# A change to a kernel

A Trainium2 kernel in Tile. Each change is traced through the code before it is run; then its result is given, and at the end why.

## The inputs

From the reference program:

~~~python
D_MODEL = 2048
BATCH = 1
SEQ = 256
DEPTH = 1
HEAD_DIM = 128
NORM_EPS = 1e-6
SB_HEADS = 8
SB_WIDTH = SB_HEADS * HEAD_DIM
SB_BLOCK = 128
CONV_WIDTH = 1024
CONV_KERNEL = 31
SGU_WIDTH = 1024
SGU_GROUPS = 8
SGU_CHUNK = 128
DIL_PATTERNS = ((128, 1), (512, 4), (2048, 16))
DIL_NGROUPS = 3
DIL_SLOTS = 8
DIL_WIDTH = DIL_SLOTS * HEAD_DIM
DIL_BLOCK = 128
N_BRANCH = 4
BRANCH_WIDTH = 1024
IN_SIZES = (SB_WIDTH, SB_WIDTH, SB_WIDTH, SB_WIDTH,
            CONV_WIDTH, CONV_WIDTH, CONV_WIDTH,
            SGU_WIDTH, SGU_WIDTH, SGU_WIDTH,
            DIL_NGROUPS * DIL_WIDTH, DIL_NGROUPS * DIL_WIDTH,
            DIL_WIDTH, DIL_WIDTH)
IN_WIDTH = 18432
kernel_name = "hybrid_sb_conv_sgu_dilated_block"
_first_inputs = setup_inputs
_narrow_inputs = setup_inputs
~~~

The reference program's inputs, by name, type and shape:

~~~text
x: float32 [1, 256, 2048]
norm_g: float32 [1, 2048]
w_in: float32 [1, 2048, 18432]
conv_w: float32 [1, 31, 1024]
conv_b: float32 [1, 1024]
conv_ln_g: float32 [1, 1024]
conv_ln_b: float32 [1, 1024]
sgu_ln_g: float32 [1, 1024]
sgu_ln_b: float32 [1, 1024]
sgu_w: float32 [1, 8, 128, 128]
sgu_b: float32 [1, 8, 128]
w_branch: float32 [1, 4, 1024, 2048]
w_gate: float32 [1, 2048, 8192]
b_gate: float32 [1, 8192]
w_out: float32 [1, 2048, 2048]
final_g: float32 [2048]
~~~

## The kernel

This version passes the check below.

~~~python
from contextlib import ExitStack
import numpy as np
import concourse.bass as bass
import concourse.tile as tile
from concourse import mybir
from concourse._compat import with_exitstack
F32 = mybir.dt.float32
F32R = mybir.dt.float32r
AF = mybir.ActivationFunctionType
ALU = mybir.AluOpType
AX = mybir.AxisListType
P = 128
S = 256
D = 2048
KD = D // P
BW = 1024
KB = BW // P
NH = 8
TAPS = 31
EPS = 1e-6
SCALE = 128 ** -0.5
NEG = -1.0e30
Y_AHEAD = 2
LOAD_AHEAD = 5
ADD_AHEAD = 3
SPLIT_AHEAD = 2
OFF = dict(a_q=0, a_k=1024, a_v=2048, a_g=3072, b_a=4096, b_b=5120, b_g=6144,
           c_u=7168, c_v=8192, c_g=9216, d_q=10240, d_k=13312, d_v=16384, d_g=17408)
BRANCH = dict(a=0, b=1, c=2, d=3)
def weight_plan():
    plan = []
    for n in ("b_a", "b_b", "b_g", "a_q", "a_k", "a_g", "c_u", "c_g", "d_g", "d_q", "d_k"):
        plan += [("in", OFF[n] // P + i) for i in range(24 if n in ("d_q", "d_k") else 8)]
    for n in ("d_v", "a_v", "c_v"):
        plan += [("inN", OFF[n] // 512 + c, q) for c in range(2) for q in range(4)]
    plan += [("gateN", g, q) for g in range(16) for q in range(4)]
    plan += [("brN", b, c, q) for b in range(4) for c in range(4) for q in range(2)]
    plan += [("out", c, q) for c in range(4) for q in range(4)]
    return plan
C_ID, C_ONE, C_SEL, C_NEGM, C_TRI = 0, 128, 256, 272, 656
C_K = 272
C_N = 784
V_NG, V_CW, V_CB, V_LG, V_LB = 0, 16, 264, 272, 280
V_N = 288
@with_exitstack
def hybrid_block(ctx: ExitStack, tc, w, x, xT, vec, bg, bgb, cst, dmask, sgu_wT, sgu_lg, sgu_lb, sgu_b, final_g, out):
    nc = tc.nc
    V, A, T = nc.vector, nc.scalar, nc.tensor
    cp = ctx.enter_context(tc.tile_pool(name="cst", bufs=1))
    big = ctx.enter_context(tc.tile_pool(name="big", bufs=1))
    s_p = ctx.enter_context(tc.tile_pool(name="s", bufs=4))
    ph_p = ctx.enter_context(tc.tile_pool(name="ph", bufs=2))
    v_p = ctx.enter_context(tc.tile_pool(name="v", bufs=1))
    st_p = ctx.enter_context(tc.tile_pool(name="st", bufs=6))
    hi_p = ctx.enter_context(tc.tile_pool(name="hi", bufs=3))
    lo_p = ctx.enter_context(tc.tile_pool(name="lo", bufs=3))
    ev_p = ctx.enter_context(tc.tile_pool(name="ev", bufs=2))
    qk_p = ctx.enter_context(tc.tile_pool(name="qk", bufs=4))
    so_p = ctx.enter_context(tc.tile_pool(name="so", bufs=5))
    sm2_p = ctx.enter_context(tc.tile_pool(name="ml", bufs=2))
    sm_p = ctx.enter_context(tc.tile_pool(name="sm", bufs=2))
    dr_p = ctx.enter_context(tc.tile_pool(name="dr", bufs=1, space=bass.MemoryType.DRAM))
    ps_x = ctx.enter_context(tc.tile_pool(name="psx", bufs=2, space=bass.MemoryType.PSUM))
    ps_n = ctx.enter_context(tc.tile_pool(name="psn", bufs=2, space=bass.MemoryType.PSUM))
    ps_t = ctx.enter_context(tc.tile_pool(name="pst", bufs=2, space=bass.MemoryType.PSUM))
    ps_s = ctx.enter_context(tc.tile_pool(name="pss", bufs=2, space=bass.MemoryType.PSUM))
    ctx.enter_context(tc.manual_schedule(engines={mybir.EngineType.PE, mybir.EngineType.Activation, mybir.EngineType.DVE, mybir.EngineType.SP}))
    index = {e: n for n, e in enumerate(weight_plan())}
    used = set()
    def split(hi, lo, src):
        A.activation(hi, src, AF.Copy)
        V.tensor_sub(lo, src, hi.bitcast(F32))
    def new_hi():
        return hi_p.tile([P, 2048], F32R, tag="hi", name="hi")
    def new_lo():
        return lo_p.tile([P, 2048], F32R, tag="lo", name="lo")
    def load(expect):
        used.add(expect)
        st = st_p.tile([P, 2048], F32, tag="st", name="st")
        nc.sync.dma_start(st[:], w[index[expect]])
        return st
    class Job:
        def __init__(self, src, mm, plus=None, post=None, keep=None, split=None, prev=None, size=1.0):
            self.src, self.mm, self.plus, self.post, self.keep, self.split = src, mm, plus, post, keep, split
            self.prev, self.size, self.cut = prev, size, False
        def do_load(self):
            src = self.src
            self.st = None if src is None else src() if callable(src) else load(src)
            self.other = load(self.plus) if self.plus is not None else None
            if self.keep is not None:
                self.keep(self.st)
        def do_add(self):
            if self.other is not None:
                if self.prev is not None and not self.prev.cut:
                    self.prev.do_lo()
                V.tensor_add(self.st[:], self.st[:], self.other[:])
        def do_hi(self):
            if self.split is None:
                self.hl = new_hi()[:], new_lo()[:]
                A.activation(self.hl[0], self.st[:], AF.Copy)
        def do_lo(self):
            if self.split is not None:
                if not self.cut:
                    self.hl = self.split(self.st)
            elif not self.cut:
                V.tensor_sub(self.hl[1], self.st[:], self.hl[0].bitcast(F32))
            self.cut = True
    prog, queue, calls = [], [], {}
    now, mains = [0], [0]
    def later(n, fn):
        t, left = now[0], n
        while left > 0 and t + 1 < len(prog):
            t += 1
            left -= prog[t].size
        calls.setdefault(max(t, now[0] + 1), []).append(fn)
    def when(ready, fn):
        if ready():
            fn()
        else:
            later(0.5, lambda: when(ready, fn))
    def step(n=1):
        for _ in range(min(n, len(queue))):
            prog.append(queue.pop(0))
    def put(job):
        prog.append(job)
        mains[0] += 1
        if mains[0] % 2 == 0 or mains[0] % 12 == 1:
            step()
    def run():
        n = len(prog)
        stages = ((LOAD_AHEAD, "do_load"), (SPLIT_AHEAD, "do_hi"), (ADD_AHEAD, "do_add"), (SPLIT_AHEAD, "do_lo"))
        begun = [0] * len(stages)
        while now[0] < n:
            t = now[0]
            for k, (ahead, name) in enumerate(stages):
                while begun[k] < min(n, t + ahead + 1):
                    getattr(prog[begun[k]], name)()
                    begun[k] += 1
            job = prog[t]
            job.mm(*job.hl)
            if job.post is not None:
                job.post()
            for fn in calls.pop(t, ()):
                fn()
            now[0] += 1
        while calls:
            for fn in calls.pop(now[0], ()):
                fn()
            now[0] += 1
    vec_sb = cp.tile([P, V_N], F32, name="vec_sb")
    nc.scalar.dma_start(vec_sb[:, 0:V_CW], vec[:, 0:V_CW])
    cst_sb = cp.tile([P, C_K], F32, name="cst_sb")
    warm = sm_p.tile([P, 2], F32, tag="rc", bufs=1, name="warm")
    nc.gpsimd.memset(warm[:], 1.0)
    A.activation(warm[:], warm[:], AF.Copy)
    ident = cst_sb[:, C_ID:C_ID + P]
    ones = cst_sb[:, C_ONE:C_ONE + P]
    def phase(name, dtype=F32):
        return ph_p.tile([P, 2048], dtype, tag="ph", name=name)
    def rsqrt(dst, src, n, shape):
        w = shape[1]
        sc = (so_p.tile([P, 2, w], F32, tag="so", name="rs") if w == S else
              ev_p.tile([P, 2, w], F32, tag=f"rs{w}", bufs=1, name="rs"))
        vp, sq = sc[:, 0, :], sc[:, 1, :]
        V.tensor_scalar(vp, src, 1.0 / n, EPS, op0=ALU.mult, op1=ALU.add)
        A.activation(sq, vp, AF.Sqrt)
        V.reciprocal(dst, sq)
        if shape[1] == 1:
            V.scalar_tensor_tensor(sq, dst, vp, dst, op0=ALU.mult, op1=ALU.mult)
        else:
            V.tensor_mul(sq, dst, dst)
            V.tensor_mul(sq, sq, vp)
        V.tensor_scalar(sq, sq, -0.5, 1.5, op0=ALU.mult, op1=ALU.add)
        V.tensor_mul(dst, dst, sq)
    xt = [phase(f"xt{i}")[:].rearrange("p (k t) -> p k t", k=KB) for i in range(2)]
    xuh = [s_p.tile([P, KB, S], F32R, tag="s", name=f"xuh{i}") for i in range(2)]
    xul = [s_p.tile([P, KB, S], F32R, tag="s", name=f"xul{i}") for i in range(2)]
    xhl = big.tile([P, KD, 2 * S], F32R, tag="xhl", name="xhl")
    rstd = sm_p.tile([P, S], F32, tag="mean", bufs=1, name="rstd")
    rstd_n = cp.tile([P, 2], F32, name="rstd_n")
    def load_x(k, n):
        nc.sync.dma_start(xt[k // 8][:, k % 8:k % 8 + n, :], xT[:, k:k + n, :])
    def norm_g(k):
        return vec_sb[:, V_NG + k:V_NG + k + 1]
    def split_x(k):
        h, l = xuh[k // 8][:, k % 8, :], xul[k // 8][:, k % 8, :]
        A.activation(h, xt[k // 8][:, k % 8, :], AF.Copy, scale=norm_g(k))
        V.scalar_tensor_tensor(l, xt[k // 8][:, k % 8, :], norm_g(k), h.bitcast(F32), op0=ALU.mult, op1=ALU.subtract)
    def h_squares():
        box["red"], rd2 = (so_p.tile([P, 2, S], F32, tag="so", name=n) for n in ("red", "rd2"))
        red = box["red"]
        for q in range(4):
            part = st_p.tile([P, 4, S], F32, tag="st", name="xsq")[:]
            A.activation(part, xt[q // 2][:, 4 * (q % 2):4 * (q % 2) + 4, :], AF.Square)
            V.tensor_reduce((red if q < 2 else rd2)[:, q % 2, :], part.rearrange("p k t -> p t k"),
                            axis=AX.X, op=ALU.add)
        V.tensor_add(red[:], red[:], rd2[:])
    def h_rms():
        red = box["red"]
        pst = ps_s.tile([P, 512], F32, tag="s", name="pst")
        T.matmul(pst[:, :S], ones, red[:, 0, :], start=True, stop=False)
        T.matmul(pst[:, :S], ones, red[:, 1, :], start=False, stop=True)
        rsqrt(rstd[:], pst[:, :S], float(D), [P, S])
    def h_split(q):
        for k in range(4 * q, 4 * q + 4):
            xk = xt[k // 8][:, k % 8, :]
            V.scalar_tensor_tensor(xk, xk, norm_g(k), rstd[:], op0=ALU.mult, op1=ALU.mult)
        ks = slice(4 * q, 4 * q + 4)
        split(xhl[:, ks, 0:S], xhl[:, ks, S:2 * S], xt[q // 2][:, 4 * (q % 2):4 * (q % 2) + 4, :])
    def h_rstd():
        psn = ps_s.tile([P, 512], F32, tag="s", name="psn")
        for b in range(2):
            T.matmul(psn[:, b:b + 1], rstd[0:1, b * P:(b + 1) * P], ones[0:1, 0:1], start=True, stop=True)
        V.tensor_copy(rstd_n[:], psn[:, 0:2])
    box = {}
    def mm_t(ps, weights, rhs):
        hi, lo = weights
        for k in range(KD):
            o = k * P
            def full(start, stop):
                T.matmul(ps[:], hi[:, o:o + P], rhs[:, k, :], start=start, stop=stop)
            def half():
                T.matmul(ps[:, 0:S], lo[:, o:o + P], rhs[:, k, 0:S], start=False, stop=False)
            if k < KD - 1:
                full(k == 0, False)
                half()
            else:
                half()
                full(False, True)
    def ft(name, i):
        return ("in", OFF[name] // P + i)
    def proj_t(e0, e1, hook, funcs=(None, None)):
        box = {}
        def mm(j):
            def fn(hi, lo):
                if j == 0:
                    box["dst"] = qk_p.tile([P, 2, S], F32, tag="qk", name="dst")
                box["ps"] = ps_t.tile([P, 512], F32, tag="t", name="ps")
                mm_t(box["ps"], (hi, lo), xhl)
            return fn
        def post(j):
            def fn():
                dst, ps = box["dst"], box["ps"]
                bt = ev_p.tile([P, S], F32, tag="bt", name="bt")
                A.activation(bt[:], ps[:, S:2 * S], AF.Copy)
                V.tensor_add(dst[:, j, :], ps[:, 0:S], bt[:])
                if funcs[j] is not None:
                    later(1, lambda: A.activation(dst[:, j, :], dst[:, j, :], funcs[j]))
                if j:
                    hook(dst)
            return fn
        for j, e in enumerate((e0, e1)):
            put(Job(e, mm(j), post=post(j)))
    def mm_n(ps, weights, k0, lh, first, last, tbs=(0, 1)):
        hi, lo = weights
        for kk in range(4):
            o = kk * 512
            for tb in tbs:
                st = first and kk == 0
                sp = last and kk == 3
                T.matmul(ps[tb][:], lh(k0 + kk, 0, tb), hi[:, o:o + 512], start=st, stop=False)
                T.matmul(ps[tb][:], lh(k0 + kk, 0, tb), lo[:, o:o + 512], start=False, stop=False)
                T.matmul(ps[tb][:], lh(k0 + kk, 1, tb), hi[:, o:o + 512], start=False, stop=sp)
    def n_banks(i, name):
        pool, tag = ((ps_n, "n"), (ps_t, "t"))[i % 2]
        return [pool.tile([P, 512], F32, tag=tag, name=name) for _ in range(2)]
    def x_lh(k, part, tb):
        return xhl[:, k, part * S + tb * P:part * S + (tb + 1) * P]
    def xu_lh(k, part, tb):
        return (xul if part else xuh)[k // 8][:, k % 8, tb * P:(tb + 1) * P]
    def first_job(q, expect, mm):
        def src():
            used.add(expect)
            st = st_p.tile([P, 2048], F32, tag="st", name="st")
            pieces = (4, 2, 1, 1)[q]
            n = 2048 // pieces
            for c in range(pieces):
                nc.sync.dma_start(st[:, c * n:(c + 1) * n], w[index[expect]][:, c * n:(c + 1) * n])
                if q == 0 and c < 2:
                    load_x(2 * c, 2)
                if q == 1:
                    load_x(4 + 4 * c, 4)
                if q == 2:
                    load_x(12, 4)
            return st
        def cut(st):
            n = 512 if q == 0 else 1024
            hi, lo = new_hi()[:], new_lo()[:]
            for o in range(0, 2048, n):
                for k in range(n // 512):
                    split_x(4 * q + o // 512 + k)
                split(hi[:, o:o + n], lo[:, o:o + n], st[:, o:o + n])
            return hi, lo
        return Job(src, mm, split=cut)
    sx = {}
    def make_sx():
        def pair(name):
            t = st_p.tile([P, 2, KB, P], F32, tag="st", name=name)
            return t[:, 0], t[:, 1]
        def quarter(q, k0, t0):
            V.tensor_add(q, xhl[:, k0:k0 + KB, t0:t0 + P].bitcast(F32), xhl[:, k0:k0 + KB, S + t0:S + t0 + P].bitcast(F32))
        def put(name, src):
            t = s_p.tile([P, 2, KB, P], F32R, tag="s", name=name)
            split(t[:, 0], t[:, 1], src)
            sx[name] = t
        def s1():
            a21, a22 = box["a21"], box["s1"] = pair("a2")
            quarter(a21, 0, P)
            quarter(a22, KB, P)
            V.tensor_sub(a22, a21, a22)
            put("s1", a22)
        def s2():
            a11, _ = box["a11"], box["a12"] = pair("a1")
            quarter(a11, 0, 0)
            V.tensor_sub(box["s1"], box["s1"], a11)
            put("s2", box["s1"])
        def s3():
            V.tensor_sub(box["a11"], box["a11"], box["a21"])
            put("s3", box["a11"])
        def n4():
            quarter(box["a12"], KB, 0)
            V.tensor_add(box["a12"], box["a12"], box["s1"])
            put("n4", box["a12"])
        for i, fn in enumerate((s1, s2, n4, s3)):
            later(i + 1, fn)
    def x_part(name):
        if name in ("a11", "a12", "a22"):
            k0, t0 = (0 if name == "a11" else KB), (P if name == "a22" else 0)
            return lambda k, part: xhl[:, k0 + k, part * S + t0:part * S + t0 + P]
        return lambda k, part: sx[name][:, part, k, :]
    def group(expect, sink, bias=None):
        box, ts, bs = {}, {}, {}
        def tile_of(c, h, j):
            return expect(c, 2 * h + j)
        def keep(name):
            t = box[name[1]] = so_p.tile([P, 512], F32, tag="so", name=name[1])
            A.activation(t[:], box[name[0]][:], AF.Copy)
        def done(tb, c, op, a, b, t):
            if op is not None:
                op(box[t][:], box[a][:], box[b][:])
            sink(tb, c, box[t], op is not None)
        def half(acc, name, j, src, plus=None, first=False, post=None, keep=None, prev=None):
            def mm(hi, lo):
                lh = x_part(name)
                if first and j == 0:
                    pool, tag = (ps_x, "x") if acc == "X" else (ps_n, "n")
                    ps = box[acc] = pool.tile([P, 512], F32, tag=tag, name=acc)
                    if bias is not None and acc != "Y":
                        r = bias + (8 if acc == "Z" else 0)
                        T.matmul(ps[:], sel[:, r:r + 1].to_broadcast([P, P]), bgr[:], start=True, stop=False)
                ps = box[acc]
                fresh = first and j == 0 and (bias is None or acc == "Y")
                for kk in range(4):
                    k, o = 4 * j + kk, kk * 512
                    for i, (part, w_) in enumerate(((0, hi), (0, lo), (1, hi))):
                        T.matmul(ps[:], lh(k, part), w_[:, o:o + 512], start=fresh and kk == i == 0,
                                 stop=j == 1 and kk == 3 and i == 2, skip_group_check=not first)
            return Job(src, mm, plus=plus, post=post if j else None, keep=keep, prev=prev, size=0.5)
        def held(j):
            return lambda: ts[j]
        V_ = V
        p1 = [half("X", "a11", j, tile_of(0, 0, j), first=True, keep=lambda st, j=j: ts.__setitem__(j, st),
                   post=lambda: keep(("X", "p1"))) for j in range(2)]
        p2 = [half("Y", "a12", j, tile_of(0, 1, j), first=True,
                   post=lambda: done(0, 0, V_.tensor_add, "Y", "p1", "p1")) for j in range(2)]
        p5 = [half("Z", "s1", j, held(j), plus=tile_of(1, 0, j), first=True, prev=p1[j],
                   post=lambda: keep(("Z", "p5"))) for j in range(2)]
        p6 = [half("X", "s2", j, held(j), plus=tile_of(1, 1, j), prev=p5[j],
                   post=lambda: keep(("X", "u2"))) for j in range(2)]
        p3 = [half("Z", "n4", j, tile_of(1, 1, j),
                   post=lambda: done(0, 1, V_.tensor_sub, "Z", "u2", "u2")) for j in range(2)]
        p7 = [half("X", "s3", j, tile_of(1, 0, j), plus=tile_of(1, 1, j),
                   post=lambda: done(1, 1, V_.tensor_sub, "p5", "X", "p5")) for j in range(2)]
        p4 = [half("X", "a22", j, held(j), plus=tile_of(0, 1, j), prev=p6[j],
                   post=lambda: done(1, 0, None, "X", "X", "X")) for j in range(2)]
        return p1 + p2 + p5 + p6 + p3 + p7 + p4
    g_dr = dr_p.tile([4, 2, P, D], F32, name="g_dr")
    y_dr = {b: dr_p.tile([P, KB, S], F32, name=f"y_dr_{b}") for b in BRANCH}
    m_dr = dr_p.tile([2, P, D], F32, name="m_dr")
    bgr = cp.tile([P, 512], F32R, name="bgr")
    sel = cp.tile([P, 16], F32R, name="sel")
    def gate_bias_load():
        b0, b1 = box["b0"], box["b1"] = [so_p.tile([P, 512], F32, tag="so", name=f"b{i}") for i in range(2)]
        nc.gpsimd.dma_start(b0[:], bg[0])
        nc.gpsimd.dma_start(b1[:], bg[1])
    def gate_bias():
        b0, b1 = box["b0"], box["b1"]
        V.tensor_add(b0[:], b0[:], b1[:])
        A.activation(sel[:], cst_sb[:, C_SEL:C_SEL + 16], AF.Copy)
        A.activation(bgr[:], b0[:], AF.Copy)
        V.tensor_sub(bgr[32:64, :], b0[32:64, :], bgr[32:64, :].bitcast(F32))
    def gate_group(b, cc):
        bi = BRANCH[b]
        def sink(tb, c, t, in_sbuf):
            def fn():
                g = t if in_sbuf else so_p.tile([P, 512], F32, tag="so", name="g")
                A.activation(g[:], t[:], AF.Sigmoid)
                o = (2 * cc + c) * 512
                nc.scalar.dma_start(g_dr[bi, tb, :, o:o + 512], g[:])
                stored.add((b, 2 * cc + c, tb))
            later(1, fn)
        return group(lambda c, q: ("gateN", bi * 4 + 2 * cc + c, q), sink, bias=bi * 2 + cc)
    def gate_plain(b, c):
        bi, acc = BRANCH[b], {}
        def fetch():
            acc["b"] = v_p.tile([P, 512], F32, tag="v", name="bgb")
            o = c * 512
            nc.gpsimd.dma_start(acc["b"][:], bgb[bi, :, o:o + 512].to_broadcast([P, 512]))
        def mm(q):
            def fn(hi, lo):
                if q == 1:
                    fetch()
                if q == 0:
                    acc["ps"] = n_banks(1, "psg")
                mm_n(acc["ps"], (hi, lo), 4 * q, x_lh, q == 0, q == 3)
            return fn
        def out_g():
            for tb in range(2):
                g = so_p.tile([P, 512], F32, tag="so", name="g")
                V.tensor_add(g[:], acc["ps"][tb][:], acc["b"][:])
                later(1, lambda tb=tb, g=g: out_s(tb, g))
        def out_s(tb, g):
            A.activation(g[:], g[:], AF.Sigmoid)
            nc.scalar.dma_start(g_dr[bi, tb, :, c * 512:(c + 1) * 512], g[:])
            stored.add((b, c, tb))
        for q in range(4):
            put(Job(("gateN", bi * 4 + c, q), mm(q), post=out_g if q == 3 else None))
    def v_plain(name, func, lh=None, pairs=None, scale=None, jobs=None):
        acc = {}
        def mm(c, q):
            def fn(hi, lo):
                if q == 0:
                    acc[c] = pairs[c]() if pairs else n_banks(1, "psv")
                mm_n(acc[c], (hi, lo), 4 * q, lh or x_lh, q == 0, q == 3)
            return fn
        def out_v(c):
            for tb in range(2):
                t = so_p.tile([P, 512], F32, tag="so", name="v")
                A.activation(t[:], acc[c][tb][:], func, scale=rstd_n[:, tb:tb + 1] if scale else 1.0)
                nc.gpsimd.dma_start(v_dr[name][:, tb, c * 512:(c + 1) * 512], t[:])
                stored.add((name, c, tb))
        for c in range(2):
            for q in range(4):
                e = ("inN", OFF[name] // 512 + c, q)
                if jobs is not None and c == 0:
                    prog.append(jobs(q, e, mm(c, q)))
                else:
                    put(Job(e, mm(c, q), post=(lambda c=c: out_v(c)) if q == 3 and not scale else None))
        return out_v
    v_dr = {n: dr_p.tile([P, 2, BW], F32, name=f"v_dr_{n}") for n in ("d_v", "a_v", "c_v")}
    stored = set()
    def load_v(name, h0):
        assert all((name, c, tb) in stored for c in range(2) for tb in range(2)), name
        v = v_p.tile([P, 2, 2 * P], F32, tag="v", name="v")
        nc.gpsimd.dma_start(v[:], v_dr[name][:, :, h0 * P:(h0 + 2) * P])
        return v
    def put_y(b, h, n, src):
        nc.gpsimd.dma_start(y_dr[b][:, h:h + n, :], src)
        stored.update((b, "y", h + k) for k in range(n))
    def marker(fn):
        prog.append(Job(None, lambda: None, split=lambda st: (), post=fn, size=0.0))
    def job_y(b, yhl):
        job = Job(None, lambda: None, split=lambda st: (), size=0.0)
        def fetch_y():
            assert all((b, "y", k) in stored for k in range(KB)), b
            yf = box["yf"] = st_p.tile([P, 2048], F32, tag="st", name="yf")
            nc.gpsimd.dma_start(yf[:], y_dr[b][:].rearrange("p k t -> p (k t)"))
        def round_y():
            yhl.extend(phase(n, F32R) for n in ("yh", "yl"))
            A.activation(yhl[0][:], box["yf"][:], AF.Copy)
            job.hl = ()
        def rest_y():
            V.tensor_sub(yhl[1][:], box["yf"][:], yhl[0][:].bitcast(F32))
        job.do_load, job.do_hi, job.do_lo, job.do_add = fetch_y, round_y, rest_y, lambda: None
        return job
    def branch(b, first=False, sink=None):
        bi, alone = BRANCH[b], not queue
        yhl, gs, ms, acc = [], {}, {}, {}
        def y_lh(k, part, tb):
            o = k * S + tb * P
            return yhl[part][:, o:o + P]
        def fetch(c):
            o = c * 512
            for tb in range(2):
                assert (b, c, tb) in stored, (b, c, tb)
                gs[c, tb] = so_p.tile([P, 512], F32, tag="so", name="gl")
                nc.gpsimd.dma_start(gs[c, tb][:], g_dr[bi, tb, :, o:o + 512])
                if not first:
                    ms[c, tb] = sm2_p.tile([P, 512], F32, tag="ml", name="ml")
                    nc.gpsimd.dma_start(ms[c, tb][:], m_dr[tb, :, o:o + 512])
        def mm(c, q):
            def fn(hi, lo):
                if q == 0:
                    acc[c] = n_banks(c if alone else 1, "psy")
                    if c == 0:
                        fetch(0)
                mm_n(acc[c], (hi, lo), 4 * q, y_lh, q == 0, q == 1)
            return fn
        def post(c):
            def fn():
                o = c * 512
                for tb in range(2):
                    g = gs[c, tb]
                    V.tensor_mul(g[:], acc[c][tb][:], g[:])
                    if not first:
                        V.tensor_add(g[:], g[:], ms[c, tb][:])
                    if sink is None:
                        nc.gpsimd.dma_start(m_dr[tb, :, o:o + 512], g[:])
                    else:
                        sink(c, tb, g)
                if c < 3:
                    fetch(c + 1)
            return fn
        prog.insert(len(prog) - Y_AHEAD, job_y(b, yhl))
        for c in range(4):
            for q in range(2):
                put(Job(("brN", bi, c, q), mm(c, q), post=post(c) if q else None))
    def xu_banks(pool, tag):
        return lambda: [pool.tile([P, 512], F32, tag=tag, name="psv") for _ in range(2)]
    nc.gpsimd.dma_start(vec_sb[:, V_CW:], vec[:, V_CW:])
    d_out = v_plain("d_v", AF.Copy, xu_lh, (xu_banks(ps_n, "n"), xu_banks(ps_x, "x")), True, first_job)
    a_out = v_plain("a_v", AF.Copy, xu_lh, (xu_banks(ps_t, "t"), xu_banks(ps_n, "n")), True)
    at = {0: lambda: nc.sync.dma_start(cst_sb[:], cst[:, 0:C_K]), 3: h_squares, 6: h_rms, 7: lambda: h_split(0),
          8: h_rstd, 9: lambda: (h_split(1), d_out(0)), 10: lambda: d_out(1), 11: lambda: h_split(2),
          12: lambda: a_out(0), 13: lambda: (h_split(3), gate_bias_load()),
          15: lambda: later(1, lambda: (a_out(1), gate_bias()))}
    for i, fn in at.items():
        prog[i].post = fn
    taps = [(i, lag) for i in range(8) for lag in range(TAPS)]
    def conv(n):
        for _ in range(min(n, len(taps))):
            i, lag = taps.pop(0)
            t = V_CW + i * TAPS + TAPS - 1 - lag
            wc = vec_sb[:, t:t + 1]
            dst, src = box["cv"][:, i, lag:S], box["glu"][:, i, 0:S - lag]
            if lag == 0:
                V.tensor_scalar(dst, src, wc, vec_sb[:, V_CB + i:V_CB + i + 1], op0=ALU.mult, op1=ALU.add)
            else:
                V.scalar_tensor_tensor(dst, src, wc, dst, op0=ALU.mult, op1=ALU.add)
    def b_unit(i):
        def hook(ab):
            def fn():
                if i == 0:
                    box["glu"], box["cv"] = (s_p.tile([P, KB, S], F32, tag="s", name=n) for n in ("glu", "cv"))
                V.tensor_mul(box["glu"][:, i, :], ab[:, 0, :], ab[:, 1, :])
                conv(5)
            later(1, fn)
            later(2, lambda: conv(5))
        proj_t(ft("b_a", i), ft("b_b", i), hook, (None, AF.Sigmoid))
    for i in range(8):
        b_unit(i)
    def d_begin():
        ph = [phase(f"ph_d{i}")[:] for i in range(2)]
        box["dmv"], box["pT"] = ph[0][:, 0:1152], ph[0][:, 1152:1536]
        es = [(ph[0][:, 1536:1920], ph[1][:, 0:768]), (ph[1][:, 768:1152], ph[1][:, 1152:1920])]
        box["es"] = [[e.rearrange("p (g t) -> p g t", g=3) for e in pair] for pair in es]
        nc.gpsimd.dma_start(box["dmv"], dmask)
    prog[18].post = (lambda f: lambda: (f and f(), d_begin()))(prog[18].post)
    def d_head(h, pair):
        h2 = h % 2
        sm_box = {}
        def scores(g, qk):
            e0, e1 = box["es"][h2]
            dmv = box["dmv"]
            if g == 0:
                sm_box["sm"] = sm_p.tile([P, 16], F32, tag="sm", name="sm")
            sm = sm_box["sm"]
            s = ps_s.tile([P, 512], F32, tag="s", name="s")
            T.matmul(s[:, 0:P], qk[:, 0, 0:P], qk[:, 1, 0:P], start=True, stop=True)
            T.matmul(s[:, P:P + S], qk[:, 0, P:S], qk[:, 1, :], start=True, stop=True)
            V.tensor_tensor_reduce(e0[:, g, :], s[:, 0:P], dmv[:, g * P:(g + 1) * P], 1.0, -3.0e38,
                                   op0=ALU.add, op1=ALU.max, accum_out=sm[:, g:g + 1])
            V.tensor_tensor_reduce(e1[:, g, :], s[:, P:P + S], dmv[:, 384 + g * S:384 + (g + 1) * S], 1.0, -3.0e38,
                                   op0=ALU.add, op1=ALU.max, accum_out=sm[:, 3 + g:4 + g])
            if g == 2:
                V.tensor_reduce(sm[:, 6:8], sm[:, 0:6].rearrange("p (b g) -> p b g", b=2), axis=AX.X, op=ALU.max)
                V.tensor_scalar(sm[:, 8:10], sm[:, 6:8], -SCALE, None, op0=ALU.mult)
                for b, e in enumerate((e0, e1)):
                    A.activation(e, e, AF.Exp, bias=sm[:, 8 + b:9 + b], scale=SCALE, accum_out=sm[:, 10 + b:11 + b])
                later(1, softmax)
        def softmax():
            sm = sm_box["sm"]
            V.reciprocal(sm[:, 12:14], sm[:, 10:12])
            for b, e in enumerate(box["es"][h2]):
                V.tensor_add(e[:, 0, :], e[:, 0, :], e[:, 1, :])
                V.tensor_add(e[:, 0, :], e[:, 0, :], e[:, 2, :])
                V.tensor_scalar(e[:, 0, :], e[:, 0, :], sm[:, 12 + b:13 + b], None, op0=ALU.mult)
            later(1, transpose)
        def transpose():
            e0, e1 = box["es"][h2]
            pp = ps_s.tile([P, 512], F32, tag="s", name="pp")
            T.transpose(pp[:, 0:P], e0[:, 0, :], ident)
            T.transpose(pp[:, P:2 * P], e1[:, 0, 0:P], ident)
            T.transpose(pp[:, 2 * P:3 * P], e1[:, 0, P:S], ident)
            A.activation(box["pT"], pp[:, 0:384], AF.Copy)
            later(1, values)
        def values():
            pT, sg, vd = box["pT"], pair["sg"], pair["v"]
            o = ps_s.tile([P, 512], F32, tag="s", name="o")
            T.matmul(o[:, 0:S], vd[:, 0, h2 * P:(h2 + 1) * P], pT[:, 0:S], start=True, stop=False)
            T.matmul(o[:, P:S], vd[:, 1, h2 * P:(h2 + 1) * P], pT[:, S:384], start=False, stop=True)
            V.tensor_mul(sg[:, h2, :], o[:, 0:S], sg[:, h2, :])
            if h2:
                put_y("d", h - 1, 2, sg[:])
        for g in range(3):
            def hook(qk, g=g):
                later(1, lambda: scores(g, qk))
                if h2 == 0 and g == 1:
                    pair["v"] = load_v("d_v", h)
                conv(4)
                later(1, lambda: conv(4))
            proj_t(ft("d_q", 8 * g + h), ft("d_k", 8 * g + h), hook)
    def bc8(ap):
        return ap.unsqueeze(1).to_broadcast([P, KB, S])
    def chan_red(src):
        red = ev_p.tile([P, S], F32, tag="bt", name="red")
        V.tensor_reduce(red[:], src.rearrange("p c t -> p t c"), axis=AX.X, op=ALU.add)
        return red
    def chan_sum(red):
        ps = ps_s.tile([P, 512], F32, tag="s", name="pcs")
        T.matmul(ps[:, 0:S], ones, red[:], start=True, stop=True)
        return ps
    def conv_norm():
        conv(len(taps))
        red = chan_red(box["cv"][:])
        later(1, lambda: conv_norm2(red))
    def conv_norm2(red):
        cv = box["cv"]
        pm = chan_sum(red)
        mean = sm_p.tile([P, S], F32, tag="mean", bufs=1, name="mean")
        A.activation(mean[:], pm[:, 0:S], AF.Copy, scale=1.0 / BW)
        V.tensor_sub(cv[:], cv[:], bc8(mean[:]))
        later(1, conv_norm_s)
    def conv_norm_s():
        csq = s_p.tile([P, KB, S], F32, tag="s", name="csq")
        A.activation(csq[:], box["cv"][:], AF.Square)
        later(1, lambda: conv_norm_r(csq))
    def conv_norm_r(csq):
        red = chan_red(csq[:])
        later(1, lambda: conv_norm3(red))
    def conv_norm3(red):
        pv = chan_sum(red)
        rs = sm_p.tile([P, S], F32, tag="mean", bufs=1, name="rs")
        rsqrt(rs[:], pv[:, 0:S], float(BW), [P, S])
        later(1, lambda: conv_norm4(rs))
    def conv_norm4(rs):
        V.tensor_mul(box["cv"][:], box["cv"][:], bc8(rs[:]))
        later(1, conv_norm5)
    def conv_norm5(i0=0):
        cv = box["cv"]
        for i in range(i0, i0 + 4):
            A.activation(cv[:, i, :], cv[:, i, :], AF.Silu, bias=vec_sb[:, V_LB + i:V_LB + i + 1],
                         scale=vec_sb[:, V_LG + i:V_LG + i + 1])
        if i0 == 0:
            later(1, lambda: conv_norm5(4))
            return
        put_y("b", 0, KB, cv[:])
        make_sx()
    for h0 in range(0, NH, 2):
        pair = {}
        def hook(sg, pair=pair, h0=h0):
            pair["sg"] = sg
            conv(4)
            later(1, (lambda: conv(4)) if h0 < 6 else conv_norm)
        proj_t(ft("d_g", h0), ft("d_g", h0 + 1), hook, (AF.Silu, AF.Silu))
        d_head(h0, pair)
        d_head(h0 + 1, pair)
    for b in "ba":
        queue += gate_group(b, 0) + gate_group(b, 1)
    def b_gate(i):
        def hook(bg):
            cn = qk_p.tile([P, 2, S], F32, tag="qk", name="cn")
            nc.gpsimd.dma_start(cn[:], y_dr["b"][:, i:i + 2, :])
            def fn():
                V.tensor_mul(bg[:], bg[:], cn[:])
                put_y("b", i, 2, bg[:])
            later(2, fn)
        proj_t(ft("b_g", i), ft("b_g", i + 1), hook, (AF.Silu, AF.Silu))
    for c in range(4):
        gate_plain("d", c)
    for i in range(0, 8, 2):
        b_gate(i)
    branch("d", first=True)
    def a_begin():
        ph, pr = phase("ph_a")[:], phase("pr_a", F32R)[:]
        box["negm"], tri = ph[:, 0:384], ph[:, 384:512]
        box["zm"], box["sp"] = (ph[:, 512 + 768 * i:1280 + 768 * i].rearrange("p (j t) -> p j t", j=2) for i in range(2))
        box["sph"], box["spl"] = (pr[:, 256 + 768 * i:1024 + 768 * i].rearrange("p (j t) -> p j t", j=2)
                                  for i in range(2))
        box["heads"] = (0, 0)
        box["tri_r"], box["ones_r"] = pr[:, 0:P], pr[:, P:2 * P]
        nc.gpsimd.dma_start(ph[:, 0:512], cst[:, C_NEGM:C_NEGM + 512])
        def fn():
            A.activation(box["tri_r"], tri, AF.Copy)
            A.activation(box["ones_r"], ones, AF.Copy)
        later(3, fn)
    marker(a_begin)
    def a_pair(h0):
        pair = {}
        def scores(j, qk):
            zm, sp = box["zm"], box["sp"]
            box["heads"] = (h0, 1) if j == 0 else None
            z = ps_s.tile([P, 512], F32, tag="s", name="z")
            T.matmul(z[:, 0:S], qk[:, 1, 0:P], qk[:, 0, :], start=True, stop=True)
            T.matmul(z[:, S:384], qk[:, 1, P:S], qk[:, 0, P:S], start=True, stop=True)
            V.scalar_tensor_tensor(zm[:, j, :], z[:, 0:384], SCALE, box["negm"], op0=ALU.mult, op1=ALU.add)
            if j:
                A.activation(sp, zm, AF.Abs)
                A.activation(sp, sp, AF.Exp, scale=-1.0)
                A.activation(sp, sp, AF.Ln, bias=1.0)
                later(1, softplus)
        def softplus():
            sp = box["sp"]
            pair["v"] = load_v("a_v", h0)
            V.scalar_tensor_tensor(sp, box["zm"], 0.0, sp, op0=ALU.max, op1=ALU.add)
            A.activation(box["sph"], sp, AF.Copy)
            later(1, rest)
        def rest():
            V.tensor_sub(box["spl"], box["sp"], box["sph"].bitcast(F32))
            later(1, sums)
        def sums():
            zm, sph, spl, tri_r, ones_r = (box[n] for n in ("zm", "sph", "spl", "tri_r", "ones_r"))
            cs = [ps_s.tile([P, 512], F32, tag="s", name="cc") for j in range(2)]
            for j, c in enumerate(cs):
                T.matmul(c[:, 0:384], tri_r, sph[:, j, :], start=True, stop=False)
                T.matmul(c[:, P:S], ones_r, sph[:, j, S:384], start=False, stop=False)
                T.matmul(c[:, P:S], ones_r, spl[:, j, S:384], start=False, stop=False)
                T.matmul(c[:, 0:384], tri_r, spl[:, j, :], start=False, stop=True)
            for j, c in enumerate(cs):
                V.tensor_sub(zm[:, j, :], zm[:, j, :], c[:, 0:384])
            A.activation(zm, zm, AF.Exp)
            later(1, values)
        def values():
            zm, va, sg = box["zm"], pair["v"], pair["sg"]
            o = ps_s.tile([P, 512], F32, tag="s", name="o")
            for j in range(2):
                T.matmul(o[:, j * S:(j + 1) * S], va[:, 0, j * P:(j + 1) * P], zm[:, j, 0:S],
                         start=True, stop=False)
                T.matmul(o[:, j * S + P:(j + 1) * S], va[:, 1, j * P:(j + 1) * P], zm[:, j, S:384],
                         start=False, stop=True)
            V.tensor_mul(sg[:], o[:].rearrange("p (j t) -> p j t", j=2), sg[:])
            put_y("a", h0, 2, sg[:])
            box["heads"] = (h0 + 2, 0)
        proj_t(ft("a_g", h0), ft("a_g", h0 + 1), lambda sg: pair.update(sg=sg), (AF.Silu, AF.Silu))
        for j in range(2):
            def hook(qk, j=j):
                later(1, lambda: when(lambda: box["heads"] == (h0, j), lambda: scores(j, qk)))
            proj_t(ft("a_q", h0 + j), ft("a_k", h0 + j), hook)
    for h0 in range(0, NH, 2):
        a_pair(h0)
    v_plain("c_v", AF.Gelu_apprx_tanh)
    def c_begin():
        swb = box["swb"] = phase("swb")[:].rearrange("p (a h t) -> p a h t", a=2, h=NH)
        lgb = box["lgb"] = phase("lgb")[:].rearrange("p (a c) -> p a c", a=2)
        nc.gpsimd.dma_start(swb[:, 0], sgu_wT)
        nc.gpsimd.dma_start(swb[:, 1], sgu_b.unsqueeze(0).to_broadcast([P, NH, P]))
        nc.gpsimd.dma_start(lgb[:, 0], sgu_lg.to_broadcast([P, BW]))
        nc.gpsimd.dma_start(lgb[:, 1], sgu_lb.to_broadcast([P, BW]))
        nc.gpsimd.affine_select(swb[:, 0], swb[:, 0], pattern=[[0, NH], [1, P]], compare_op=ALU.is_ge, fill=0.0,
                                base=0, channel_multiplier=-1)
        assert all(("c_v", c, tb) in stored for c in range(2) for tb in range(2))
        vc = box["vc"] = st_p.tile([P, 2, BW], F32, tag="st", name="vc")
        nc.gpsimd.dma_start(vc[:], v_dr["c_v"][:])
        later(2, c_norm)
    def c_norm():
        vc, lgb = box["vc"], box["lgb"]
        mv = sm_p.tile([P, 2, 2], F32, tag="mv", bufs=1, name="mv")
        bst = sm_p.tile([P, 2, 2, 6], F32, tag="bst", bufs=1, name="bst")
        rc = sm_p.tile([P, 2], F32, tag="rc", bufs=1, name="rc")
        for tb in range(2):
            for c in range(2):
                V.bn_stats(bst[:, tb, c, :], vc[:, tb, c * 512:(c + 1) * 512])
            V.bn_aggr(mv[:, tb, :], bst[:, tb, :, :])
        rsqrt(rc[:], mv[:, :, 1], 1.0, [P, 2])
        def apply(tb):
            V.tensor_scalar(vc[:, tb, :], vc[:, tb, :], mv[:, tb, 0:1], rc[:, tb:tb + 1],
                            op0=ALU.subtract, op1=ALU.mult)
            V.tensor_mul(vc[:, tb, :], vc[:, tb, :], lgb[:, 0, :])
            V.tensor_add(vc[:, tb, :], vc[:, tb, :], lgb[:, 1, :])
            nc.gpsimd.dma_start(v_dr["c_v"][:, tb], vc[:, tb])
            stored.add(("c_norm", tb))
        for tb in range(2):
            later(tb + 1, lambda tb=tb: apply(tb))
    marker(c_begin)
    def c_unit(i):
        def mix(ug):
            assert ("c_norm", 1) in stored
            if i % 2 == 0:
                box["vn"] = load_v("c_v", i)
            def fn():
                vc, swb, i2 = box["vn"], box["swb"], i % 2
                pz = ps_s.tile([P, 512], F32, tag="s", name="pz")
                for tb in range(2):
                    T.matmul(pz[:, tb * P:(tb + 1) * P], vc[:, tb, i2 * P:(i2 + 1) * P], swb[:, 0, i, :],
                             start=True, stop=True)
                zt = ev_p.tile([P, 2, P], F32, tag="bt", name="zt")
                V.tensor_add(zt[:], pz[:, 0:S].rearrange("p (b t) -> p b t", b=2),
                             swb[:, 1, i, :].unsqueeze(1).to_broadcast([P, 2, P]))
                V.tensor_mul(ug[:, 0, :], ug[:, 0, :], zt[:].rearrange("p b t -> p (b t)"))
                V.tensor_mul(ug[:, 0, :], ug[:, 0, :], ug[:, 1, :])
                put_y("c", i, 1, ug[:, 0:1, :])
                box["mixed"] = i + 1
            later(1 if i % 2 else 3, fn)
        proj_t(ft("c_u", i), ft("c_g", i), lambda ug: later(3, lambda: when(lambda: i % 2 or box.get("mixed", 0) >= i, lambda: mix(ug))), (AF.Gelu_apprx_tanh, AF.Silu))
    for i in range(8):
        c_unit(i)
    gate_plain("c", 0)
    gate_plain("c", 1)
    branch("b")
    gate_plain("c", 2)
    assert not queue
    branch("a")
    gate_plain("c", 3)
    mh, ml, held = [], [], {}
    def turn(c):
        if c == 0:
            mh.extend(s_p.tile([P, KB, S], F32R, tag="s", name=f"mh{i}") for i in range(2))
            ml.extend(s_p.tile([P, KB, S], F32R, tag="s", name=f"ml{i}") for i in range(2))
        for f0 in (0, 2):
            pt = ps_x.tile([P, 512], F32, tag="x", name="pt")
            for f in range(2):
                for tb in range(2):
                    o = f * S + tb * P
                    T.transpose(pt[:, o:o + P], held[c, tb][:, (f0 + f) * P:(f0 + f + 1) * P], ident)
            ks = slice(4 * (c % 2) + f0, 4 * (c % 2) + f0 + 2)
            src = pt[:].rearrange("p (f t) -> p f t", f=2)
            A.activation(mh[c // 2][:, ks, :], src, AF.Copy)
            V.tensor_sub(ml[c // 2][:, ks, :], src, mh[c // 2][:, ks, :].bitcast(F32))
    def sink_c(c, tb, g):
        held[c, tb] = g
        if tb:
            later(2, lambda: turn(c))
    branch("c", sink=sink_c)
    def out_begin():
        box["fg"] = st_p.tile([P, D], F32, tag="st", name="fg")
        nc.gpsimd.dma_start(box["fg"][:], final_g.to_broadcast([P, D]))
        box["r"] = [phase(f"r{i}") for i in range(2)]
        box["ss"] = sm_p.tile([P, 2, 4], F32, tag="ss", bufs=1, name="ss")
        box["wh"] = big.tile([P, 4, 2048], F32R, tag="xhl", name="wh")
        sq1 = sm_p.tile([P, 2], F32, tag="rc", bufs=1, name="sq1")
        A.activation(sq1[:], ones[:, 0:2], AF.Sqrt)
    def m_lh(k, part, tb):
        return (ml if part else mh)[k // 8][:, k % 8, tb * P:(tb + 1) * P]
    def finish(c, ps, tb):
        r, ss, fg = box["r"], box["ss"], box["fg"]
        cs = slice(c * 512, (c + 1) * 512)
        xr = qk_p.tile([P, 512], F32, tag="qk", name="xr")
        nc.gpsimd.dma_start(xr[:], x[tb * P:(tb + 1) * P, cs])
        V.tensor_add(xr[:], ps[tb][:], xr[:])
        sq = so_p.tile([P, 512], F32, tag="so", name="sq")
        A.activation(sq[:], xr[:], AF.Square, accum_out=ss[:, tb, c:c + 1])
        V.tensor_mul(r[tb][:, cs], xr[:], fg[:, cs])
    def store(tb):
        r, ss = box["r"], box["ss"]
        sr = sm_p.tile([P, 1], F32, tag="sr", bufs=2, name="sr")
        V.tensor_reduce(sr[:], ss[:, tb, :], axis=AX.X, op=ALU.add)
        rf = sm_p.tile([P, 1], F32, tag="rf", bufs=2, name="rf")
        rsqrt(rf[:], sr[:], float(D), [P, 1])
        for c in range(4):
            cs = slice(c * 512, (c + 1) * 512)
            if c == 3:
                A.activation(r[tb][:, cs], r[tb][:, cs], AF.Copy, scale=rf[:])
            else:
                V.tensor_scalar(r[tb][:, cs], r[tb][:, cs], rf[:], None, op0=ALU.mult)
            (nc.scalar if c % 2 else nc.sync).dma_start(out[tb * P:(tb + 1) * P, cs], r[tb][:, cs])
    acc, wts = {}, {}
    def out_mm(c, q):
        def fn(hi, lo):
            if q == 0:
                acc[c] = n_banks(c, "pso")
            mm_n(acc[c], (hi, lo), 4 * q, m_lh, q == 0, q == 3)
        return fn
    def last_split(q):
        def fn(st):
            hi, lo = box["wh"][:, q, :], (new_lo() if q < 2 else new_hi())[:]
            split(hi, lo, st[:])
            wts[q] = hi, lo
            return hi, lo
        return fn
    def last_mm(tb, q):
        def fn(*hl):
            if tb == q == 0:
                acc[3] = n_banks(1, "pso")
            mm_n(acc[3], wts[q], 4 * q, m_lh, q == 0, q == 3, tbs=(tb,))
        return fn
    for c in range(3):
        for q in range(4):
            prog.append(Job(("out", c, q), out_mm(c, q)))
        prog[-1].post = lambda c=c: [finish(c, acc[c], tb) for tb in range(2)]
    prog[-12].post = out_begin
    for tb in range(2):
        for q in range(4):
            prog.append(Job(("out", 3, q), last_mm(0, q), split=last_split(q)) if tb == 0 else
                        Job(None, last_mm(1, q), split=lambda st: ()))
        prog[-1].post = lambda tb=tb: (finish(3, acc[3], tb), store(tb))
    run()
    assert len(used) == len(index)
def _layouts(i):
    f = np.float32
    w_in, w_gate, w_br, w_out = (np.asarray(i[n])[0] for n in ("w_in", "w_gate", "w_branch", "w_out"))
    plan = weight_plan()
    w = np.empty((len(plan), P, 2048), f)
    for n, e in enumerate(plan):
        if e[0] == "in":
            m = w_in
            w[n] = m[:, e[1] * P:(e[1] + 1) * P].reshape(KD, P, P).transpose(1, 0, 2).reshape(P, 2048)
        else:
            m = {"inN": w_in, "gateN": w_gate, "out": w_out}[e[0]] if e[0] != "brN" else w_br[e[1]]
            c, q = e[-2:]
            m = m[q * 512:(q + 1) * 512, c * 512:(c + 1) * 512]
            w[n] = m.reshape(4, P, 512).transpose(1, 0, 2).reshape(P, 2048)
    x = np.ascontiguousarray(np.asarray(i["x"])[0])
    xT = np.ascontiguousarray(x.T.reshape(KD, P, S).transpose(1, 0, 2))
    def col(a, n):
        return np.asarray(a).reshape(n, P).T
    vec = np.concatenate([
        col(i["norm_g"], 16),
        np.asarray(i["conv_w"])[0].reshape(TAPS, KB, P).transpose(2, 1, 0).reshape(P, KB * TAPS),
        col(i["conv_b"], 8), col(i["conv_ln_g"], 8), col(i["conv_ln_b"], 8)], axis=1).astype(f, copy=False)
    r = np.arange(P)
    s, q = r[:, None], np.arange(S)[None, :]
    negm = np.concatenate([np.where(s < q, 0.0, NEG), np.where(s + P < q[:, P:], 0.0, NEG)], axis=1)
    sel = (r[:, None] == np.arange(16)) | (r[:, None] == np.arange(16) + 32)
    cst = np.concatenate([np.eye(P), np.ones((P, P)), sel, negm, r[:, None] >= r[None, :]], axis=1).astype(f)
    bg = np.zeros((2, P, 512), f)
    b_gate = np.asarray(i["b_gate"])[0].reshape(8, 2, 512)
    for o in (0, 32):
        bg[0, o:o + 8] = bg[0, o + 8:o + 16] = b_gate[:, 0]
        bg[1, o + 8:o + 16] = b_gate[:, 1]
    dm = []
    for t0, n in ((0, P), (P, S)):
        rel = (r[:, None] + t0) - np.arange(n)[None, :]
        for window, dil in ((128, 1), (512, 4), (2048, 16)):
            dm.append(np.where((rel >= 0) & (rel <= window) & (rel % dil == 0), 0.0, NEG))
    dmask = np.concatenate(dm, axis=1).astype(f)
    return dict(
        w=w, x=x, xT=xT, vec=np.ascontiguousarray(vec), bg=bg, bgb=np.asarray(i["b_gate"], f).reshape(4, 1, D), cst=np.ascontiguousarray(cst), dmask=dmask,
        sgu_wT=np.ascontiguousarray(np.asarray(i["sgu_w"])[0].transpose(2, 0, 1)),
        sgu_lg=np.asarray(i["sgu_ln_g"]).reshape(1, BW), sgu_lb=np.asarray(i["sgu_ln_b"]).reshape(1, BW),
        sgu_b=np.asarray(i["sgu_b"])[0], final_g=np.asarray(i["final_g"]).reshape(1, D))
def kernel(**inputs):
    import concourse.bacc as _bacc
    from concourse.bass_utils import run_bass_kernel_spmd as _run
    nc = _bacc.Bacc("TRN2", target_bir_lowering=False, num_devices=1)
    arrays, args = {}, []
    for name, a in _layouts(inputs).items():
        a = np.ascontiguousarray(a)
        arrays[f"in_{name}_dram"] = a
        args.append(nc.dram_tensor(f"in_{name}_dram", a.shape, mybir.dt.from_np(a.dtype), kind="ExternalInput").ap())
    args.append(nc.dram_tensor("out_0_dram", (S, D), F32, kind="ExternalOutput").ap())
    with tile.TileContext(nc, schedule_with_timeline_sim=True) as tc:
        hybrid_block(tc, *args)
    r = _run(nc, [arrays], core_ids=[0])
    return r.results[0]["out_0_dram"].reshape(1, S, D)
~~~

## The check

Each version is built for the chip and then run in the instruction-level simulator with its race detector on. The run must end, and the outputs must be finite and agree with the reference within bounds. A version can fail by a data race, a semaphore race, a deadlock, NaN or inf, wrong values, a read of memory that it has not written, or a refusal by the build. The simulator fills memory that was never written with NaN and refuses most reads of bytes that still belong to an earlier tile. Tile gives a tile its slot at its first write; tiles of one tag take their slots in the order in which the code first writes them, while other ready work may be reordered; a deadlock over slots is found when the kernel is built.

## Change 1, to the kernel above

~~~diff
--- before.py
+++ after.py
@@ -124,7 +124,7 @@
     def put(job):
         prog.append(job)
         mains[0] += 1
-        if mains[0] % 2 == 0 or mains[0] % 12 == 1:
+        if mains[0] % 2 == 0 or mains[0] % 8 == 1:
             step()
     def run():
         n = len(prog)
@@ -262,7 +262,7 @@
                 T.matmul(ps[tb][:], lh(k0 + kk, 0, tb), lo[:, o:o + 512], start=False, stop=False)
                 T.matmul(ps[tb][:], lh(k0 + kk, 1, tb), hi[:, o:o + 512], start=False, stop=sp)
     def n_banks(i, name):
-        pool, tag = ((ps_n, "n"), (ps_t, "t"))[i % 2]
+        pool, tag = ((ps_s, "s"), (ps_t, "t"))[i % 2]
         return [pool.tile([P, 512], F32, tag=tag, name=name) for _ in range(2)]
     def x_lh(k, part, tb):
         return xhl[:, k, part * S + tb * P:part * S + (tb + 1) * P]
@@ -403,7 +403,8 @@
     def gate_plain(b, c):
         bi, acc = BRANCH[b], {}
         def fetch():
-            acc["b"] = v_p.tile([P, 512], F32, tag="v", name="bgb")
+            pool, tag = (sm2_p, "ml") if b == "d" else (v_p, "v")
+            acc["b"] = pool.tile([P, 512], F32, tag=tag, name="bgb")
             o = c * 512
             nc.gpsimd.dma_start(acc["b"][:], bgb[bi, :, o:o + 512].to_broadcast([P, 512]))
         def mm(q):
@@ -411,7 +412,7 @@
                 if q == 1:
                     fetch()
                 if q == 0:
-                    acc["ps"] = n_banks(1, "psg")
+                    acc["ps"] = n_banks(c, "psg")
                 mm_n(acc["ps"], (hi, lo), 4 * q, x_lh, q == 0, q == 3)
             return fn
         def out_g():
@@ -474,7 +475,7 @@
         job.do_load, job.do_hi, job.do_lo, job.do_add = fetch_y, round_y, rest_y, lambda: None
         return job
     def branch(b, first=False, sink=None):
-        bi, alone = BRANCH[b], not queue
+        bi = BRANCH[b]
         yhl, gs, ms, acc = [], {}, {}, {}
         def y_lh(k, part, tb):
             o = k * S + tb * P
@@ -491,7 +492,7 @@
         def mm(c, q):
             def fn(hi, lo):
                 if q == 0:
-                    acc[c] = n_banks(c if alone else 1, "psy")
+                    acc[c] = n_banks(c, "psy")
                     if c == 0:
                         fetch(0)
                 mm_n(acc[c], (hi, lo), 4 * q, y_lh, q == 0, q == 1)
@@ -665,8 +666,6 @@
         proj_t(ft("d_g", h0), ft("d_g", h0 + 1), hook, (AF.Silu, AF.Silu))
         d_head(h0, pair)
         d_head(h0 + 1, pair)
-    for b in "ba":
-        queue += gate_group(b, 0) + gate_group(b, 1)
     def b_gate(i):
         def hook(bg):
             cn = qk_p.tile([P, 2, S], F32, tag="qk", name="cn")
@@ -677,6 +676,9 @@
             later(2, fn)
         proj_t(ft("b_g", i), ft("b_g", i + 1), hook, (AF.Silu, AF.Silu))
     for c in range(4):
+        if c == 1:
+            for b in "ba":
+                queue += gate_group(b, 0) + gate_group(b, 1)
         gate_plain("d", c)
     for i in range(0, 8, 2):
         b_gate(i)
@@ -707,23 +709,24 @@
             if j:
                 A.activation(sp, zm, AF.Abs)
                 A.activation(sp, sp, AF.Exp, scale=-1.0)
-                A.activation(sp, sp, AF.Ln, bias=1.0)
-                later(1, softplus)
+                later(1, log)
+        def log():
+            A.activation(box["sp"], box["sp"], AF.Ln, bias=1.0)
+            later(1, softplus)
         def softplus():
             sp = box["sp"]
             pair["v"] = load_v("a_v", h0)
             V.scalar_tensor_tensor(sp, box["zm"], 0.0, sp, op0=ALU.max, op1=ALU.add)
             A.activation(box["sph"], sp, AF.Copy)
-            later(1, rest)
-        def rest():
-            V.tensor_sub(box["spl"], box["sp"], box["sph"].bitcast(F32))
             later(1, sums)
         def sums():
             zm, sph, spl, tri_r, ones_r = (box[n] for n in ("zm", "sph", "spl", "tri_r", "ones_r"))
+            V.tensor_sub(spl, box["sp"], sph.bitcast(F32))
             cs = [ps_s.tile([P, 512], F32, tag="s", name="cc") for j in range(2)]
             for j, c in enumerate(cs):
                 T.matmul(c[:, 0:384], tri_r, sph[:, j, :], start=True, stop=False)
                 T.matmul(c[:, P:S], ones_r, sph[:, j, S:384], start=False, stop=False)
+            for j, c in enumerate(cs):
                 T.matmul(c[:, P:S], ones_r, spl[:, j, S:384], start=False, stop=False)
                 T.matmul(c[:, 0:384], tri_r, spl[:, j, :], start=False, stop=True)
             for j, c in enumerate(cs):
~~~

### Trace

1. The diff, hunk by hunk.
- `put`: the extra queue step moves from `mains % 12 == 1` to `mains % 8 == 1`. It touches the interleaving of half-size group jobs.
- `n_banks`: an even index now draws from `ps_s` tag "s" (2 slots) instead of `ps_n` tag "n".
- `gate_plain.fetch`: for "d" the bias tile is in `sm2_p` "ml" (2 slots), otherwise still "v" (1 slot).
- `gate_plain.mm`: `n_banks(1)` becomes `n_banks(c)`, so c = 0, 2 use "s" and c = 1, 3 use "t".
- `branch`: `alone` goes, and `n_banks(c)` is used always.
- The queue is filled after `gate_plain("d", 0)` instead of before it.
- `a_pair`: `Ln` moves to a new `log`, `rest` is folded into `sums`, and the four matmuls per head become two loops.

2. Queue count: does `assert not queue` still hold? Puts before the gates: d_v 4 (its c = 0 jobs are appended directly), a_v 8, b_unit 16, heads 4 × 14 = 56, so 84. Then `gate_plain("d", 0)` takes puts 85 to 88, and the queue of 4 × 14 = 56 jobs is filled.
Up to the assert: 12 + 8 + 8 + 24 + 8 + 16 + 8 + 8 + 4 = 96 puts, numbers 89 to 184. Even numbers give 48 steps; 89, 97, ..., 177 give 12. That is 60 ≥ 56, and the assert holds.

3. Are the gates stored before the branches fetch them? Five steps come per 8 puts. The 28 jobs of "b" are out by put 132, and branch "b" begins at 173. The 56th job follows put 177; its sink runs one unit later, and branch "a" begins at 185. The `assert (b, c, tb) in stored` lines are met.

4. Bias tile in "ml". The tile is [P, 512] F32, the same shape as the other "ml" tiles, so there is no growth. `branch("d", first=True)` loads no `ms`, so the next "ml" users are in branch "b", long after the d gates' adds. Writer and reader share `acc["b"]`. Closed.

5. `a_pair`. `log` reads and writes `box["sp"]` after both activations, all on ScalarE through tracked tiles. `softplus` writes `sph`, and `sums` writes `spl` by `V.tensor_sub(spl, box["sp"], sph.bitcast(F32))` before the matmuls that read it. The chain log, softplus, sums, values is as long as the old one, and `box["heads"]` still holds back the next pair until `values`.

6. The regrouped matmuls: does a second start clear anything? `cs[0]` and `cs[1]` are separate one-bank tiles. The Trainium skill's PSUM page says that a first matmul clears bits over its own 2 KiB bank only, so opening head 1's group leaves head 0's bits alone. Each bank still sees its start first and its stop last. Closed.

7. Now the "s" tag. Its other users are the score, transpose, value and channel-sum tiles, and there are just two slots. `n_banks(0)` takes both at once, and in `gate_plain` they are held from q = 0 until `out_g` reads them after q = 3. Question: does any "s" tile get its first write between those two points?

8. By hand around put 84, the last projection of `d_head(7)`, g = 2. Its post calls `hook(dst)`, which does `later(1, lambda: scores(g, qk))`. At that moment in program construction the queue was empty for puts 84 to 88, because the fill now follows `gate_plain("d", 0)`; no half jobs lie between. So `later` advances to t = put 85 (size 1.0), which is gate "d", c = 0, q = 0.

9. At put 85, `run` does `job.mm(*job.hl)` first. With q == 0 this is `acc["ps"] = n_banks(0, "psg")`, two "s" tiles, and `mm_n` writes both with `start=True` for kk = 0. Then `calls.pop(t)` runs `scores(2, qk)`:
`s = ps_s.tile([P, 512], F32, tag="s", name="s")` and `T.matmul(s[:, 0:P], qk[:, 0, 0:P], ...)`.
This is the third "s" tile, and its first write needs a slot from one of the two psg tiles (earlier "s" tiles have already given their slots to psg, since first writes keep code order).

10. When is a psg slot released? Its last accesses are q = 1, 2, 3 (puts 86, 87, 88) on TensorE and `V.tensor_add(g[:], acc["ps"][tb][:], ...)` in the post of put 88. All of those matmuls are written after the score matmul.

11. Could the q = 1 to 3 matmuls overtake the score matmul? The kernel sets `tc.manual_schedule(engines={mybir.EngineType.PE, ...})`, whose set includes PE, Activation, DVE and SP, so the printed order is what PE issues. The TensorE page also says that matmuls start and complete in program order; only weight loads are pulled ahead. The score matmul waits for a slot that the matmuls behind it must free. That is a cycle: score matmul → release of psg[0] → q = 3 matmuls → score matmul.

12. Does the head's later chain also land inside the hold? `softmax` is at put 86, `transpose` (tile `pp`) at 87, and `values` (tile `o`) at 88 after its post. `pp` at 87 is likewise before q = 3. In the old code these gate tiles came from `ps_t`, so the "s" slots were free for the head.

13. A second place: gate "c", c = 0. The post of put 164 (`c_unit(7)`) does `later(3, ...)`. The following sizes are half 0.5, put 165 1.0, put 166 1.0, half 0.5, so `mix` runs at the half after q = 1. As i = 7 is odd, `later(1, fn)` runs `fn` after put 167, q = 2. It writes `pz` in "s" while gate "c" holds both slots until q = 3 at 168. This is the same cycle again.

14. Other even users. Gate "d", c = 2: the head is finished by then, and `b_gate` uses no "s" tile. Branch "d", c = 0 and 2: `a_pair` scores start later, after c = 3 in "t". Branches "a", "b", "c": `turn` uses `ps_x`. The output phase, c = 0 and 2, has no other "s" tile. These are clean; the queued groups' Y and Z in "n" no longer meet `n_banks`.

15. Weighing. The cycle at put 85 is met first and depends on no timing, only on PE order and two "s" slots; the one at put 167 is the same kind. No race or value fault was found before it. The build is forecast to report a slot deadlock. The one uncertainty is how strictly `manual_schedule` holds PE to the written order.

Verdict before the run: it deadlocks (chance of passing: 5 in 100).

### Result

The version deadlocked.

~~~text
DeadlockException: Deadlock detected!
Tile bgb_4835 (needed by I-4836, InstDMACopy from kernel.py::409) is waiting for a slot of tag 'ml' of pool 'ml' (bufs=2); all of that tag's slots are held by bgb_4495, bgb_4664.
Tile v_6524 (needed by I-6525, InstDMACopy from kernel.py::456) is waiting for a slot of tag 'v' (without tag= or offset=, a tile's tag is its name) of pool 'v' (bufs=1); all of that tag's slots are held by v_4020.
Tile s_4480 (needed by I-4481, InstMatmult from kernel.py::570) is waiting for a slot of tag 's' (without tag= or offset=, a tile's tag is its name) of pool 'pss' (bufs=2); all of that tag's slots are held by psg_4454, psg_4455.
Tile st_4602 (needed by I-4603, InstDMACopy from kernel.py::80) is waiting for a slot of tag 'st' (without tag= or offset=, a tile's tag is its name) of pool 'st' (bufs=6); all of that tag's slots are held by st_4349, st_4402, st_4448, st_4489, st_4528, st_4563.
If the tiles on a line above must be live at the same time, raise bufs= for their tag or give some of them another tag.
  line 954, in kernel: with tile.TileContext(nc, schedule_with_timeline_sim=True) as tc:
~~~

## Trying a fix

Steps 9 to 11 found it: `s_4480` is the score tile, `psg_4454` and `psg_4455` gate "d" c = 0's banks. Step 13 gives the twin in gate "c". Both c = 0 gates need "t" banks; c = 2 may keep "s".

~~~diff
--- before.py
+++ after.py
@@ -413,5 +413,5 @@
                     fetch()
                 if q == 0:
-                    acc["ps"] = n_banks(c, "psg")
+                    acc["ps"] = n_banks(c or 1, "psg")
                 mm_n(acc["ps"], (hi, lo), 4 * q, x_lh, q == 0, q == 3)
             return fn
~~~

With c = 0 in "t", head 7's chain through put 88 and the mixes at put 167 find "s" free. Gate "d" c = 2 takes "s" at put 93, branch "b" at 173, after those chains. The "ml" and "v" lines should go with the blocked order. Two adjacent gates now share "t", as in the passing kernel. The remaining risk is the new interleaving against the six "st" and five "so" slots, which the first stop may have hidden. Chance of passing: 85 in 100.

The patched version passed the check.

The run confirms that moving c = 0 of the plain gates off "s" ends the deadlock and that the new interleaving fits the "st" and "so" slots in the check; the patched version was not run on a chip. The patch cures the fault. It gives up the bank alternation between c = 0 and c = 1: both now take the two "t" slots, so the first matmuls of c = 1 wait for the adds that read the banks of c = 0, as in the passing kernel. The effect on gate "c" was not tested alone.

## Why change 1 failed

The code supplies the rule. `PE` is in the set given to `manual_schedule`, so TensorE issues in written order. A matmul that first writes an "s" tile cannot be overtaken by the later matmuls that must run before an "s" slot is free.

Before the change, `n_banks(1, "psg")` put every plain gate on `ps_t`, which the heads' score chain does not use. The waits on tags "ml", "v" and "st" were likely downstream of the same stop: they went when only the banks of c = 0 changed.

On a chip. The build stops while the instructions are being ordered, so no program exists and nothing reaches a chip.

The trace in hindsight. The forecast was right, and steps 8 to 11 decided it.

Step 7 is false in "Its other users are the score, transpose, value and channel-sum tiles": `pst`, `psn`, `cc` and `pz` also use "s" (step 13 itself uses `pz`). Nothing hangs on it.

The counts recomputed agree: 84, 88, 96 and 60 against 56 jobs.

Step 13's second cycle, `pz` after put 167, follows from the code but was not run alone. The patched version lacks it, because gate "c" takes `n_banks(1)` at c = 0 and c = 1 and first takes "s" at c = 2, put 181.

Step 15's doubt about how strictly `manual_schedule` binds PE is settled: the build found the cycle.

To carry over. When accumulators that live across several jobs move to a pool whose every slot they fill, list each call, deferred calls of earlier work included, that first writes a tile of that tag before the accumulators' last use. If such a write comes after the accumulators' first writes, its engine is kept in written order and the last use needs later work of the same engine, the build deadlocks.
